# A change to a kernel

A Trainium2 kernel in raw Bass. Each change is traced through the code before it is run; then its result is given, and at the end why.

## The inputs

From the reference program:

~~~python
D_MODEL = 1024
BATCH = 1
SEQ = 512
DEPTH = 2
GRID_W = 64
CTX_LEN = 256
N_MOD = 6
LN_EPS = 1e-6
DEEPNORM_ALPHA = (2 * DEPTH) ** 0.25
DEEPNORM_BETA = (8 * DEPTH) ** -0.25
MLA_HEADS = 8
MLA_Q_RANK = 384
MLA_KV_RANK = 256
MLA_NOPE = 64
MLA_ROPE = 32
MLA_V = 64
MLA_SCALE = (MLA_NOPE + MLA_ROPE) ** -0.5
ROPE_BASE = 10000.0
ATTN_BLOCK = 128
GLA_HEADS = 4
GLA_DK = 64
GLA_DV = 128
GLA_GATE_RANK = 16
GLA_TAU = 16.0
GLA_CHUNK = 64
EV_WIDTHS = (MLA_Q_RANK, MLA_KV_RANK, MLA_ROPE,
             GLA_HEADS * GLA_DK, GLA_HEADS * GLA_DK, GLA_HEADS * GLA_DV, GLA_HEADS * GLA_DV,
             GLA_GATE_RANK, GLA_GATE_RANK)
EV_SPLITS = tuple(sum(EV_WIDTHS[:i + 1]) for i in range(len(EV_WIDTHS) - 1))
EV_IN = sum(EV_WIDTHS)
MIX_OUT = MLA_HEADS * MLA_V + GLA_HEADS * GLA_DV
RG_WIDTH = 1280
RG_BLOCKS = 10
RG_BW = RG_WIDTH // RG_BLOCKS
RG_CONV = 4
RG_CONV_LEFT = 2
RG_C = 8.0
PEER_HEADS = 8
PEER_NK = 128
PEER_N = PEER_NK * PEER_NK
PEER_TOPK = 16
~~~

The reference program's inputs, by name, type and shape:

~~~text
x: float32 [1, 512, 1024]
c: float32 [1, 1024]
ctx: float32 [1, 256, 1024]
c_ctx: float32 [1024]
mod_w: float32 [2, 1024, 6144]
mod_b: float32 [2, 6144]
ln_g: float32 [2, 2, 1024]
ln_b: float32 [2, 2, 1024]
ev_w_in: float32 [1, 1024, 2240]
ev_q_norm: float32 [1, 384]
ev_kv_norm: float32 [1, 256]
ev_w_uq: float32 [1, 384, 768]
ev_w_ukv: float32 [1, 256, 1024]
ev_gla_wa2: float32 [1, 2, 16, 256]
ev_gla_ba: float32 [1, 2, 256]
ev_gla_norm: float32 [1, 512]
ev_w_out: float32 [1, 1024, 1024]
od_w_in: float32 [1, 1024, 2560]
od_conv_w: float32 [1, 4, 1280]
od_conv_b: float32 [1, 1280]
od_gate_w: float32 [1, 2, 2, 10, 128, 128]
od_gate_b: float32 [1, 2, 2, 1280]
od_lambda: float32 [1, 2, 1280]
od_w_out: float32 [1, 1280, 1024]
peer_wq: float32 [2, 1024, 2048]
peer_k1: float32 [2, 128, 128]
peer_k2: float32 [2, 128, 128]
peer_u: float32 [2, 16384, 1024]
peer_v: float32 [2, 16384, 1024]
~~~

## The kernel

This version passes the check below. Parts that the changes do not touch are left out, as marked.

~~~python
from contextlib import ExitStack, contextmanager
from itertools import count
import numpy as np
import concourse.bass as bass
from concourse import mybir
F32 = mybir.dt.float32
F16 = mybir.dt.float16
I32 = mybir.dt.int32
U32 = mybir.dt.uint32
ALU = mybir.AluOpType
ACT = mybir.ActivationFunctionType
AX = mybir.AxisListType
P = 128
D = 1024
KD = D // P
SEQ, CTX = 512, 256
TOK = CTX + SEQ
TILES = TOK // P
CTX_TILES = CTX // P
N_MOD = 6
# ... lines 21 to 32 left out
PH, PK, PTOP = 8, 128, 16
# ... lines 34 to 42 left out
class InOrder:
    def __init__(self, eng, sem):
        self.eng, self.sem, self.n, self.base = eng, sem, 0, 0
    def start(self, i, per):
        self.base, self.n = i * per, 0
    def mark(self, ins):
        self.n += 1
        ins.then_inc(self.sem, 1)
    def wait(self):
        self.eng.wait_ge(self.sem, self.base + self.n)
# ... lines 53 to 57 left out
def modulation_vectors(nc, io, mods, ones, H, ident):
    LOADS = 2 * N_MOD
    with ExitStack() as c:
        sb = lambda n, s: c.enter_context(nc.sbuf_tensor(n, s, F32))
# ... lines 62 to 65 left out
        with signals(nc, "cond_in", "bias_in", "silu_done", "rows_done", "stored", "rows_in",
# ... lines 67 to 70 left out
            with nc.Block() as block:
                @block.sync
                def _(sp):
# ... lines 74 to 82 left out
                    sp.dma_start(mods, rows[:, :]).then_inc(stored, 16)
                    sp.wait_ge(stored, 16)
                @block.scalar
                def _(act):
# ... lines 87 to 89 left out
                    act.dma_start(H[:, 0:CTX_TILES, :], io["ctx"].rearrange("(t p) d -> p t d", p=P)).then_inc(rows_in, 16)
                    act.dma_start(H[:, CTX_TILES:TILES, :], io["x"].rearrange("(t p) d -> p t d", p=P)).then_inc(rows_in, 16)
                    act.dma_start(ident[:, :], io["ident"]).then_inc(rows_in, 16)
# ... lines 93 to 119 left out
def modulate_columns(nc, mods, H, hh, hl, ident, layer, shift, first_tile, tag):
    o_sh, o_sc = (layer * N_MOD + shift) * D, (layer * N_MOD + shift + 1) * D
    tiles = list(range(first_tile, TILES))
    with ExitStack() as c:
# ... lines 124 to 126 left out
        with signals(nc, "vec_in", "scaled", "modulated", "turned", "high_done", "low_done") as (
                vec_in, scaled, modulated, turned, high_done, low_done):
            with nc.Block() as block:
                @block.sync
                def _(sp):
                    for v in range(2):
                        sp.dma_start(vec[:, 2 * v, :], row_to_all(mods[v, o_sh:o_sh + D], D)).then_inc(vec_in, 16)
                        sp.dma_start(vec[:, 2 * v + 1, :], row_to_all(mods[v, o_sc:o_sc + D], D)).then_inc(vec_in, 16)
# ... lines 135 to 163 left out
                def _(act):
                    for i, t in enumerate(tiles):
                        act.wait_ge(turned, i + 1)
                        nc.scalar.activation(hh[:, :, i * P:i * P + P], pt[i % 2][:, :, :], ACT.Copy).then_inc(high_done, 1)
def three_products(high, low, by_high, by_low):
    return (high, by_high), (high, by_low), (low, by_high)
def project_l0(nc, io, hh, hl, PT, V):
    with ExitStack() as c:
        sb = lambda n, s, d=F32: c.enter_context(nc.sbuf_tensor(n, s, d))
# ... lines 173 to 179 left out
        ps = [c.enter_context(nc.psum_tensor(f"pps{j}", [P, 1024], F32)) for j in range(2)]
# ... lines 181 to 246 left out
        sb = lambda n, s: c.enter_context(nc.sbuf_tensor(n, s, F32))
# ... lines 248 to 293 left out
def attention(nc, io, PT, MIX, ident):
    PAIRS = HEADS // 2
    with ExitStack() as c:
        sb = lambda n, s: c.enter_context(nc.sbuf_tensor(n, s, F32))
# ... lines 298 to 306 left out
        ps = lambda n, s: c.enter_context(nc.psum_tensor(n, s, F32))
        A = [ps(f"at_A{j}", [P, 1024]) for j in range(2)]
# ... lines 309 to 314 left out
        with signals(nc, *names) as (cs_in, w_in0, w_in1, proj_done, qkv_copied, roped, score, maxed, exped,
# ... lines 316 to 318 left out
            with nc.Block() as block:
# ... lines 320 to 379 left out
                def _(act):
# ... lines 381 to 384 left out
                    with act.Fori(0, PAIRS) as it:
                        for j in range(2):
                            h6 = it * 12 + 6 * j
                            act.wait_ge(proj_done, it * 2 + (j + 1))
                            nc.scalar.activation(q[j][0:64, :], A[0][0:64, 0:TOK], ACT.Copy).then_inc(qkv_copied, 1)
                            nc.scalar.activation(k[j][0:64, :], A[1][0:64, 0:TOK], ACT.Copy).then_inc(qkv_copied, 1)
# ... lines 391 to 451 left out
        sb = lambda n, s: c.enter_context(nc.sbuf_tensor(f"{n}{p}", s, F32))
# ... lines 453 to 538 left out
def gla_states(nc, V, ident, p, g):
    with ExitStack() as c:
# ... lines 541 to 544 left out
        kw, S, dec = g["kw"], g["S"], g["dec"]
        with signals(nc, "turned", "copied", "update_done", "state_done", "own") as (turned, copied, update_done, state_done, own):
            with nc.Block() as block:
# ... lines 548 to 573 left out
                def _(dve):
                    step = InOrder(dve, own)
                    for d in range(2):
# ... lines 577 to 579 left out
                        for ch, nxt in zip(order[1:], order[2:]):
                            ins = nc.vector.scalar_tensor_tensor(S[:, d, nxt, :], S[:, d, ch, :], dec[:, d, ch:ch + 1], slot(ch),
# ... lines 582 to 588 left out
        qe, ke, qs, S, sc = g["qe"], g["ke"], g["qs"], g["S"], g["sc"]
# ... lines 590 to 634 left out
        sb = lambda n, s: c.enter_context(nc.sbuf_tensor(n, s, F32))
# ... lines 636 to 673 left out
def gla(nc, io, PT, V, MIX, ident, ones):
    with ExitStack() as c:
        sb = lambda n, s, d=F32: c.enter_context(nc.sbuf_tensor(n, s, d))
# ... lines 677 to 682 left out
             "S": sb("g_S", [P, 2, CHUNKS, GDV]),
# ... lines 684 to 698 left out
        for p in range(GH // 2):
            gla_decays(nc, io, PT, p, g)
            gla_states(nc, V, ident, p, g)
            gla_outputs(nc, V, MIX, keep, p, g)
    gla_norm_gate(nc, io, PT, MIX, ones)
def project_and_norm(nc, io, mods, H, src, w_name, tiles, layer, which, tag, after=None, out=None):
    n = len(tiles)
    if after:
        hh, hl, ident, next_layer, shift, HS = after
        rows_of = lambda i: HS if HS is not None and i == n - 1 else tmp[i % 2]
    o_gate = (layer * N_MOD + 2 + 3 * which) * D
    row = 2 * layer + which
    YB = 3
    nk = src.shape[1] if w_name else 0
    with ExitStack() as c:
        sb = lambda n, s: c.enter_context(nc.sbuf_tensor(f"{tag}_{n}", s, F32))
# ... lines 715 to 720 left out
        ps = [c.enter_context(nc.psum_tensor(f"{tag}_ps{j}", [P, D], F32)) for j in range(2)]
        if after:
            mvec = sb("mvec", [P, 4, D])
            tmp = [sb(f"tmp{j}", [P, D]) for j in range(2)]
            pt = [c.enter_context(nc.psum_tensor(f"{tag}_pt{j}", [P, KD, P], F32)) for j in range(2)]
        with signals(nc, "mvec_in", "shifting", "modulated", "turned", "high_done", "low_done", "vec_in", "prod", "read", "var_done", "rooted", "eps_set", "scaled", "normed", "own", "pown", "stored",
                     *[f"w_in{k}" for k in range(nk)]) as (
                mvec_in, shifting, modulated, turned, high_done, low_done, vec_in, prod, read, var_done, rooted, eps_set, scaled, normed, own, pown, stored, *w_in):
            with nc.Block() as block:
                @block.sync
                def _(sp):
# ... lines 732 to 734 left out
                    for v in range(2):
                        sp.dma_start(vec[:, v, :], row_to_all(mods[v, o_gate:o_gate + D], D)).then_inc(vec_in, 16)
                    sp.dma_start(vec[:, 2, :], row_to_all(io["ln_g"][row], D)).then_inc(vec_in, 16)
                    sp.dma_start(vec[:, 3, :], row_to_all(io["ln_b"][row], D)).then_inc(vec_in, 16)
                    if after:
                        for v in range(2):
                            for x in range(2):
                                o = (next_layer * N_MOD + shift + x) * D
                                sp.dma_start(mvec[:, 2 * v + x, :], row_to_all(mods[v, o:o + D], D)).then_inc(mvec_in, 16)
                    if out is not None:
                        rows = out.rearrange("(t p) d -> p t d", p=P)
                        for i, t in enumerate(tiles):
                            sp.wait_ge(normed, i + 1)
                            sp.dma_start(rows[:, i, :], H[:, t, :]).then_inc(stored, 16)
                        sp.wait_ge(stored, 16 * n)
                @block.tensor
                def _(pe):
# ... lines 752 to 761 left out
                    def turn(i):
# ... lines 763 to 765 left out
                        for k in range(KD):
                            last = nc.tensor.transpose(pt[i % 2][:, k, :], rows_of(i)[:, k * P:k * P + P], ident[:, :])
# ... lines 768 to 774 left out
                def _(act):
                    def high(i):
                        act.wait_ge(turned, i + 1)
                        nc.scalar.activation(hh[:, :, i * P:i * P + P], pt[i % 2][:, :, :], ACT.Copy).then_inc(high_done, 1)
# ... lines 779 to 786 left out
                def _(dve):
# ... lines 788 to 792 left out
                    def gather(i):
# ... lines 794 to 801 left out
                        nc.vector.tensor_tensor(yi[:, :], f, vec[:, 1 if t < CTX_TILES else 0, :], ALU.mult).then_inc(read, 1)
                        dve.wait_ge(read, i + 1)
                        step(nc.vector.scalar_tensor_tensor(yi[:, :], H[:, t, :], ALPHA, yi[:, :], ALU.mult, ALU.add))
                        for h in range(2):
                            step.mark(nc.vector.bn_stats(stats[:, i % YB, h, :], yi[:, h * 512:h * 512 + 512]))
# ... lines 807 to 813 left out
                    def modulate(i):
                        t = tiles[i]
                        v = 1 if t < CTX_TILES else 0
# ... lines 817 to 819 left out
                        nc.vector.scalar_tensor_tensor(rows_of(i)[:, :], mvec[:, 2 * v + 1, :], 1.0, H[:, t, :],
# ... lines 821 to 823 left out
                    def low(i):
                        dve.wait_ge(high_done, i + 1)
                        nc.vector.tensor_tensor(hl[:, :, i * P:i * P + P], pt[i % 2][:, :, :], hh[:, :, i * P:i * P + P],
# ... lines 827 to 837 left out
                def _(pool):
                    step = InOrder(pool, pown)
                    pool.wait_ge(vec_in, 64)
                    for i, t in enumerate(tiles):
                        pool.wait_ge(scaled, i + 1)
                        step(nc.gpsimd.tensor_tensor(y[i % YB][:, :], y[i % YB][:, :], vec[:, 2, :], ALU.mult))
                        nc.gpsimd.tensor_tensor(H[:, t, :], y[i % YB][:, :], vec[:, 3, :], ALU.add).then_inc(normed, 1)
def peer_scores(nc, io, hh, hl, scores, layer, first_tile):
# ... lines 846 to 848 left out
    nt = TILES - first_tile
    with ExitStack() as c:
        w = [c.enter_context(nc.sbuf_tensor(f"sc_w{j}{layer}", [P, KD, P], F32)) for j in range(2)]
        wh = [c.enter_context(nc.sbuf_tensor(f"sc_wh{j}{layer}", [P, KD, P], F16)) for j in range(2)]
        wl = [c.enter_context(nc.sbuf_tensor(f"sc_wl{j}{layer}", [P, KD, P], F16)) for j in range(2)]
# ... lines 854 to 856 left out
        so = [c.enter_context(nc.sbuf_tensor(f"sc_so{j}{layer}", [P, nt, P], F32)) for j in range(2)]
        Q = [c.enter_context(nc.psum_tensor(f"sc_Q{j}{layer}", [P, 1024], F32)) for j in range(2)]
        S = [c.enter_context(nc.psum_tensor(f"sc_S{j}{layer}", [P, 8, P], F32)) for j in range(2)]
        with signals(nc, "keys_in", "w_in0", "w_in1", "q_prod", "q_copied", "s_prod", "s_copied", "stored0", "stored1",
# ... lines 861 to 863 left out
            with nc.Block() as block:
                @block.sync
                def _(sp):
                    sp.dma_start(keys[:, :, :], io["peer_keys"][layer]).then_inc(keys_in, 16)
                    with sp.Fori(0, N // 2) as it:
# ... lines 869 to 872 left out
                def _(pool):
# ... lines 874 to 877 left out
                    with pool.Fori(0, N // 2) as it:
# ... lines 879 to 885 left out
                def _(pe):
                    pe.sem_inc(q_prod, 2)
                    pe.wait_ge(keys_in, 16)
                    with pe.Fori(0, N // 2) as it:
                        for j in range(2):
                            pe.wait_ge(w_cut, it * 2 + (j + 3))
                            pe.wait_ge(q_copied, it * 2 + (j + 1))
                            for a, n in spans:
                                for k in range(KD):
                                    for x, (lhs, rhs) in enumerate(three_products(wh, wl, hh, hl)):
# ... lines 896 to 898 left out
                        for j in range(2):
                            pe.wait_ge(q_copied, it * 2 + (j + 3))
                            pe.wait_ge(s_copied, it * 2 + (j + 1))
                            for t in range(nt):
# ... lines 903 to 905 left out
                def _(act):
# ... lines 907 to 909 left out
                    with act.Fori(0, N // 2) as it:
                        for j in range(2):
                            act.wait_ge(q_prod, it * 2 + (j + 3))
                            act.wait_ge(s_prod, it * 2 + (j + 1))
                            nc.scalar.activation(qT[j][:, 0:nt * P], Q[j][:, 0:nt * P], ACT.Copy).then_inc(q_copied, 1)
# ... lines 915 to 921 left out
                def _(dve):
# ... lines 923 to 925 left out
                    with dve.Fori(0, PH) as h:
                        for j in range(2):
                            dve.wait_ge(s_prod, h * 2 + (j + 3))
                            dve.wait_ge(stored[j], h * 16 + 16)
                            nc.vector.tensor_copy(so[j][:, :, :], S[j][:, 0:nt, :]).then_inc(s_copied, 1)
RECTS = ((0, 1, 16), (1, 4, 8), (4, 8, 4), (8, 16, 1))
CAND = sum((a1 - a0) * nb for a0, a1, nb in RECTS)
def choose_and_activate(nc, io, ident, hh, hl, scores, gates, acts, chosen_rows, chosen_gates, layer, first_tile, sparse, full):
    c0 = first_tile * P
# ... lines 935 to 949 stand in the diff
        uh = [sb(f"uh{b}", [P, KD, P], F16) for b in range(2)]
        ul = [sb(f"ul{b}", [P, KD, P], F16) for b in range(2)]
        ga = [sb(f"ga{b}", [P, NT]) for b in range(2)]
        s = sb("s", [P, 2 * PH, P])
        s2 = sb("s2", [P, 2 * PH, P])
        top = sb("top", [P, PH, 2, PTOP])
        ti = sb("ti", [P, PH, 2, PTOP], U32)
        cand = sb("cand", [P, PH, CAND])
        cand2 = sb("cand2", [P, PH, CAND])
        tif = sb("tif", [P, 2, PH, PTOP])
        pick = tif[:, 0, :, :]
        ci = sb("ci", [P, PH, CAND])
        best = sb("best", [P, PH, PTOP])
        pos = sb("pos", [P, PH, PTOP], U32)
        posf = sb("posf", [P, PH, PTOP])
        match = sb("match", [P, PTOP, CAND])
        whole = sb("whole", [P, 3, PH, PTOP], I32)
        ex = sb("ex", [P, PH, PTOP])
# ... lines 968 to 974 stand in the diff
        high = sb("high", [P, P], F16)
# ... lines 976 to 984 stand in the diff
        with signals(nc, *names) as (
                u_in0, u_in1, act_stored0, act_stored1, u_high, u_cut, first_done, gelu_done, iota_in, score_in, s_read,
                shifted, exped, chosen, turned, cols_done, hot_done, prod, read, gate_stored, own, gown, pown):
            u_in, act_stored = (u_in0, u_in1), (act_stored0, act_stored1)
            u_src = io["peer_u"][layer]
            def schedule(eng, chunk, begin, midway, choose, step_of, store):
                def gates_of(n):
                    with eng.Fori(0, TURNS) as k:
                        done = 0
                        for e in range(E):
                            while done * E < beside * (e + 1):
                                chunk(n * (CT // 2) + k * (beside // 2) + (ahead // 2 + done // 2), done % 2)
                                done += 1
                            step_of(n, k, e)
                def choices_of(n, last):
# ... lines 1000 to 1008 stand in the diff
                            midway(n)
                    choose(n)
                choices_of(0, None)
                with eng.Fori(0, nt - 1) as n:
                    begin(n)
                    gates_of(n)
                    choices_of(n + 1, n)
                if sparse:
                    begin(nt - 1)
                gates_of(nt - 1)
                for x in range(tail):
                    if x % 2 == 0 and x // 2 < PARTS:
                        store(nt - 1, x // 2)
                    chunk((CT * nt + x) // 2, x % 2)
                    if sparse and x == tail // 2:
                        midway(nt)
            with nc.Block() as block:
                @block.sync
                def _(sp):
                    sp.dma_start(iota32[:, :], io["iota"]).then_inc(iota_in, 16)
                    with sp.Fori(0, PCH // 2) as k:
# ... lines 1030 to 1033 left out
                def _(pool):
                    pool.sem_inc(u_cut, 2)
                    with pool.Fori(0, PCH // 2) as k:
# ... lines 1037 to 1041 left out
                def _(pe):
                    def chunk(m, b):
                        pe.wait_ge(u_cut, m * 2 + (b + 3))
                        pe.wait_ge(gelu_done, m * 2 + (b + 1))
                        for k in range(KD):
                            for x, (lhs, rhs) in enumerate(three_products(uh, ul, hh, hl)):
                                for a, w in spans:
                                    last = nc.tensor.matmul(A[b][:, a:a + w], lhs[b][:, k, :], rhs[:, k, a:a + w],
                                                            start=(k == 0 and x == 0), stop=(k == KD - 1 and x == 2))
                        last.then_inc(first_done, 1)
                    def choose(n):
                        pe.wait_ge(chosen, n + 1)
                        pe.wait_ge(read, n * STEPS + 2)
                        for x in range(3):
                            last = nc.tensor.transpose(T[:, x, :], sel[:, x, :, :].rearrange("p h k -> p (h k)"), ident[:, :])
                        last.then_inc(turned, 1)
                    def gate_step(n, k, e):
# ... lines 1059 to 1061 left out
                        for x in range(B):
                            for part in range(1, PARTS_OF):
                                last = nc.tensor.matmul(G[j][:, x, :], hot[j][:, x, part, :], hot[j][:, x, 0, :],
# ... lines 1065 to 1068 left out
                    schedule(pe, chunk, nothing, nothing, choose, gate_step, nothing)
                @block.scalar
                def _(act):
# ... lines 1072 to 1074 left out
                    def chunk(m, b):
                        if not (isinstance(m, int) and 2 * m + b == PCH - 1):
                            cast(m + b, 1 - b)
                        act.wait_ge(first_done, m * 2 + (b + 3))
                        act.wait_ge(act_stored[b], m * 16 + 16)
                        nc.scalar.activation(ga[b][:, :], A[b][:, 0:NT], ACT.Gelu).then_inc(gelu_done, 1)
                        act.wait_ge(gelu_done, m * 2 + (b + 3))
                        act.dma_start(acts[bass.ds(m * 2 + b, 1), :, 0:NT].rearrange("o p t -> p (o t)"), ga[b][:, :]).then_inc(act_stored[b], 16)
# ... lines 1083 to 1088 left out
                    def gate_step(n, k, e):
                        if e == 0:
                            act.wait_ge(gate_stored, n * (16 * PARTS) + 16)
                        act.wait_ge(prod, n * STEPS + k * E + (e + 3))
                        nc.scalar.activation(stage[:, :, bass.ds(k * (E * B) + e * B, B)], G[e % 2][:, :, :].rearrange("p x i -> p i x"),
                                             ACT.Copy).then_inc(read, 1)
                    def store(n, part):
                        act.wait_ge(read, n * STEPS + (STEPS + 2))
                        rows = slice(part * (P // PARTS), (part + 1) * (P // PARTS))
# ... lines 1098 to 1105 left out
                    schedule(act, chunk, load_scores, exponentials, lambda n: None, gate_step, store)
                    for b in range(2):
                        act.wait_ge(act_stored[b], 8 * PCH + 16)
                    act.wait_ge(gate_stored, 16 * PARTS * nt + 16)
                @block.vector
                def _(dve):
                    step = InOrder(dve, own)
                    gstep = InOrder(dve, gown)
                    def settle():
                        step.wait()
                        step.mark(nc.vector.memset(tick[:, :], 0.0))
                    def best16(src, rest, values, places):
                        n = len(src)
                        for x in range(n):
                            step.mark(nc.vector.max(values[x][:, 0:8], src[x]))
                        settle()
                        for x in range(n):
                            step.mark(nc.vector.max_index(places[x][:, 0:8], values[x][:, 0:8], src[x]))
                            step.mark(nc.vector.match_replace(rest[x], values[x][:, 0:8], src[x], -3.0e38))
                        settle()
                        for x in range(n):
                            step.mark(nc.vector.max(values[x][:, 8:16], rest[x]))
                        settle()
                        for x in range(n):
                            step.mark(nc.vector.max_index(places[x][:, 8:16], values[x][:, 8:16], rest[x]))
                        settle()
                    def choices(n, gathered=False):
                        step.start(n, CHOICE_STEPS)
                        dve.wait_ge(score_in, n * 16 + 16)
                        step.mark(nc.vector.memset(tick[:, :], 0.0))
# ... lines 1136 to 1139 left out
                        step.mark(nc.vector.tensor_scalar(tif[:, 0, :, :], ti[:, :, 0, :], float(PK), None, ALU.mult))
                        step(nc.vector.tensor_copy(tif[:, 1, :, :], ti[:, :, 1, :]))
                        at = 0
                        for a0, a1, nb in RECTS:
# ... lines 1144 to 1147 left out
                            step.mark(nc.vector.tensor_tensor(grid(cand), first(top[:, :, 0, :]), second(top[:, :, 1, :]), ALU.add))
                            step.mark(nc.vector.tensor_tensor(grid(ci), first(tif[:, 0, :, :]), second(tif[:, 1, :, :]), ALU.add))
                            at += (a1 - a0) * nb
                        settle()
                        heads = range(PH)
                        best16([cand[:, h, :] for h in heads], [cand2[:, h, :] for h in heads],
                               [best[:, h, :] for h in heads], [pos[:, h, :] for h in heads])
                        nc.vector.tensor_tensor(ex[:, :, :], best[:, :, :], best[:, :, 0:1].broadcast_to([P, PH, PTOP]),
                                                ALU.subtract).then_inc(shifted, 1)
# ... lines 1157 to 1163 stand in the diff
                            nc.vector.tensor_copy(chosen_rows[:, :], pick.rearrange("p h k -> p (h k)"))
                        step(nc.vector.tensor_copy(whole[:, 0, :, :], pick))
                        step.mark(nc.vector.tensor_scalar(whole[:, 1, :, :], whole[:, 0, :, :], 7, None, ALU.logical_shift_right))
                        step(nc.vector.tensor_scalar(whole[:, 2, :, :], whole[:, 0, :, :], PK - 1, None, ALU.bitwise_and))
                        step(nc.vector.tensor_copy(sel[:, 0:2, :, :], whole[:, 1:3, :, :]))
                        dve.wait_ge(exped, n + 1)
                        step(nc.vector.tensor_reduce(sm[:, :, 0], ex[:, :, :], AX.X, ALU.add))
                        step(nc.vector.reciprocal(sm[:, :, 1], sm[:, :, 0]))
                        shares = chosen_gates[:, :].rearrange("p (h k) -> p h k", h=PH) if gathered else sel[:, 2, :, :]
                        step(nc.vector.tensor_tensor(shares, ex[:, :, :], sm[:, :, 1:2].broadcast_to([P, PH, PTOP]), ALU.mult))
                        dve.sem_inc(chosen, 1)
                        assert step.n == CHOICE_STEPS, step.n
# ... lines 1176 to 1182 stand in the diff
                        if not full:
                            dve.wait_ge(cols_done, n * 2 + 1)
                            gstep.base, gstep.n = n * (STEPS + 1) + 1, 0
                            gstep(nc.vector.tensor_copy(high[:, :], cols[:, 2, :]))
                            nc.vector.tensor_tensor(cols[:, 3, :], cols[:, 2, :], high[:, :], ALU.subtract).then_inc(cols_done, 1)
                        with dve.Fori(0, TURNS) as k:
                            if full:
                                gstep.base, gstep.n = n * STEPS + k * E + 1, 0
                            else:
                                gstep.base, gstep.n = n * (STEPS + 1) + k * E + 2, 0
                            for e in range(E):
                                j = e % 2
                                dve.wait_ge(prod, n * STEPS + k * E + (e + 1))
                                if e == 0:
                                    dve.wait_ge(cols_done, n + 1 if full else n * 2 + 2)
# ... lines 1198 to 1208 stand in the diff
                        gates_of(n)
                        choices(n + 1)
                    gates_of(nt - 1)
                    if sparse:
                        choices(nt, True)
CHOICE_STEPS = 1 + (5 * 2 * PH + 4) + 2 + (2 * 4 + 1) + (5 * PH + 4) + 1 + PH * PTOP + 4 + 3
def combine_experts(nc, io, gates, acts, ACC, layer, first_tile):
    c0 = first_tile * P
    NT = TOK - c0
# ... lines 1218 to 1222 left out
    assert 2 * NP % BANKS == 0
    with ExitStack() as c:
        sb = lambda n, s, d=F32: c.enter_context(nc.sbuf_tensor(f"ex_{n}{layer}", s, d))
        vr = [sb(f"vr{b}", [P, D]) for b in range(GC)]
        gr = [sb(f"gr{b}", [P, NT]) for b in range(GC)]
        ar = [sb(f"ar{b}", [P, NT]) for b in range(GC)]
        vh = [sb(f"vh{b}", [P, GC, D], F16) for b in range(2)]
        vl = [sb(f"vl{b}", [P, GC, D], F16) for b in range(2)]
        wh = [sb(f"wh{b}", [P, GC, NT], F16) for b in range(2)]
        wl = [sb(f"wl{b}", [P, GC, NT], F16) for b in range(2)]
        R = [c.enter_context(nc.psum_tensor(f"ex_R{b}{layer}", [P, 512], F32)) for b in range(BANKS)]
        names = ["second_done", "v_cut", "w_cut", "added", "cleared", "v_high", "w_high", "weighed"] + [f"{x}_in{b}" for x in "vga" for b in range(GC)]
        with signals(nc, *names) as sems:
# ... lines 1236 to 1238 left out
            with nc.Block() as block:
                @block.sync
                def _(sp):
                    with sp.Fori(0, NG) as g:
                        for x in range(GC):
# ... lines 1244 to 1246 left out
                            sp.dma_start(ar[x][:, :], acts[bass.ds(s, 1), :, 0:NT].rearrange("o p t -> p (o t)")).then_inc(a_in[x], 16)
# ... lines 1248 to 1250 left out
                def _(pool):
                    pool.sem_inc(v_cut, 4)
                    with pool.Fori(0, NG // 2) as it:
# ... lines 1254 to 1259 left out
                def _(act):
                    with act.Fori(0, NG // 2) as it:
# ... lines 1262 to 1269 left out
                def _(pe):
                    pe.sem_inc(second_done, 2 * NP)
                    with pe.Fori(0, NG // 2) as it:
# ... lines 1273 to 1284 left out
                def _(dve):
# ... lines 1286 to 1305 left out
                    with dve.Fori(0, NG // 2 - 1) as it:
# ... lines 1307 to 1313 left out
def combine_with_gathers(nc, io, gates, acts, chosen_rows, chosen_gates, HS, ACC, layer, first_tile):
    c0 = first_tile * P
    NT = TOK - c0 - P
# ... lines 1317 to 1322 left out
    assert 2 * NP % BANKS == 0
# ... lines 1324 to 1327 left out
    with ExitStack() as c:
        sb = lambda n, s, d=F32: c.enter_context(nc.sbuf_tensor(f"ex_{n}{layer}", s, d))
        vr = [sb(f"vr{b}", [P, D]) for b in range(GC)]
        gr = [sb(f"gr{b}", [P, NT]) for b in range(GC)]
        ar = [sb(f"ar{b}", [P, NT]) for b in range(GC)]
        vh = [sb(f"vh{b}", [P, GC, D], F16) for b in range(2)]
        vl = [sb(f"vl{b}", [P, GC, D], F16) for b in range(2)]
        wh = [sb(f"wh{b}", [P, GC, NT], F16) for b in range(2)]
        wl = [sb(f"wl{b}", [P, GC, NT], F16) for b in range(2)]
# ... lines 1337 to 1341 left out
        R = [c.enter_context(nc.psum_tensor(f"ex_R{b}{layer}", [P, 512], F32)) for b in range(BANKS)]
        hp = c.enter_context(nc.psum_tensor(f"ex_hp{layer}", [P, D], F32))
        sum_ps = c.enter_context(nc.psum_tensor(f"ex_sum{layer}", [P, D], F32))
# ... lines 1345 to 1347 left out
        with signals(nc, *names) as sems:
# ... lines 1349 to 1353 left out
            with nc.Block() as block:
                @block.sync
                def _(sp):
                    with sp.Fori(0, NG) as g:
                        for x in range(GC):
                            s = g * GC + x
                            sp.wait_ge(w_cut, s + 1)
                            sp.dma_start(gr[x][:, :], gates[bass.ds(s, 1), :, c0:c0 + NT].rearrange("o p t -> p (o t)")).then_inc(g_in[x], 16)
                            sp.dma_start(ar[x][:, :], acts[bass.ds(s, 1), :, 0:NT].rearrange("o p t -> p (o t)")).then_inc(a_in[x], 16)
# ... lines 1363 to 1365 left out
                def _(pool):
# ... lines 1367 to 1392 left out
                    with pool.Fori(0, NG // 2 - 1) as it:
# ... lines 1394 to 1397 left out
                def _(act):
                    act.wait_ge(rows_ready, 1)
                    nc.scalar.activation(hp[:, :], HS[:, :], ACT.Copy).then_inc(rows_ready, 1)
# ... lines 1401 to 1411 left out
                    with act.Fori(0, NG // 2 - 1) as it:
# ... lines 1413 to 1423 left out
                def _(pe):
                    pe.sem_inc(second_done, 2 * NP)
                    with pe.Fori(0, NG // 2) as it:
# ... lines 1427 to 1504 left out
        sb = lambda n: c.enter_context(nc.sbuf_tensor(f"dr_{n}", [P, RG_N, 2], F32))
# ... lines 1506 to 1535 left out
def rglru(nc, io, hh, hl, MIX, rates):
    ZC, ZX = RG_LEFT, RG_LEFT + CTX + (RG_CONV - 1 - RG_LEFT) + RG_LEFT
    ZN = ZX + SEQ + (RG_CONV - 1 - RG_LEFT)
    with ExitStack() as c:
        sb = lambda n, s: c.enter_context(nc.sbuf_tensor(f"rg_{n}", s, F32))
        wp = [sb(f"wp{j}", [P, 2, KD, P]) for j in range(2)]
        ph, pl = ([c.enter_context(nc.sbuf_tensor(f"rg_{n}{j}", [P, 2, KD, P], F16)) for j in range(2)] for n in ("ph", "pl"))
# ... lines 1543 to 1551 left out
        ps = lambda n, s: c.enter_context(nc.psum_tensor(f"rg_{n}", s, F32))
        B = ps("B", [P, 512])
        Z = ps("Z", [P, 1024])
        G = [ps(f"G{g}", [P, 1024]) for g in range(2)]
        with signals(nc, "wp_in0", "wp_in1", "wg_in0", "wg_in1", "proj", "copied", "conv", "gate", "sig", "decayed",
# ... lines 1557 to 1559 left out
            def loop(eng, near, far, branch):
                near(0, 0)
                branch(0, 0)
                with eng.Fori(0, RG_N // 2 - 1) as it:
# ... lines 1564 to 1570 left out
            with nc.Block() as block:
                @block.sync
                def _(sp):
# ... lines 1574 to 1582 left out
                    with sp.Fori(1, RG_N // 2) as it:
# ... lines 1584 to 1589 left out
                def _(pool):
# ... lines 1591 to 1594 left out
                    with pool.Fori(0, RG_N // 2) as it:
                        step.base, step.n = it * 4 + 1, 0
                        for j in range(2):
                            pool.wait_ge(wp_in[j], it * 16 + 16)
                            pool.wait_ge(branch_done, it * 2 + (j + 1))
                            for b in range(2):
                                step(nc.gpsimd.tensor_tensor(ph[j][:, b], wp[j][:, b], zeros, ALU.add))
                                ins = nc.gpsimd.tensor_tensor(pl[j][:, b], wp[j][:, b], ph[j][:, b], ALU.subtract)
                            ins.then_inc(wp_cut, 1)
                @block.tensor
                def _(pe):
                    def project(out, b, j, s, n):
                        for k in range(KD):
                            for x, (lhs, rhs) in enumerate(three_products(ph, pl, hh, hl)):
# ... lines 1609 to 1616 left out
                    def branch(m, j):
                        pe.wait_ge(copied, m * 4 + (2 * j + 2))
                        project(B[:, :], 0, j, CTX, SEQ).then_inc(branch_done, 1)
# ... lines 1620 to 1634 left out
                def _(act):
                    step = InOrder(act, aown)
                    def near(m, j):
                        act.wait_ge(proj, m * 4 + (2 * j + 2))
                        step.mark(nc.scalar.activation(z[j][:, ZC:ZC + CTX], Z[:, 0:CTX], ACT.Copy))
                        nc.scalar.activation(z[j][:, ZX:ZX + SEQ], Z[:, CTX:TOK], ACT.Copy).then_inc(copied, 1)
                    def branch(m, j):
                        act.wait_ge(branch_done, m * 2 + (j + 3))
                        act.wait_ge(y_done, m * 2 + (j + 1))
                        nc.scalar.activation(gb[j][:, :], B[:, :], ACT.Gelu).then_inc(copied, 1)
# ... lines 1645 to 1664 left out
                def _(dve):
# ... lines 1666 to 1668 left out
                    def near(m, j):
# ... lines 1670 to 1675 left out
                        for o, s, n in segs:
                            s -= RG_LEFT
                            step.mark(nc.vector.tensor_scalar(cv[j][:, o:o + n], z[j][:, s:s + n], cn[j][:, 4:5], cn[j][:, 8:9],
                                                              ALU.mult, ALU.add))
                        for tap in range(1, RG_CONV):
                            step.wait()
                            for o, s, n in segs:
                                s += tap - RG_LEFT
                                ins = nc.vector.scalar_tensor_tensor(cv[j][:, o:o + n], z[j][:, s:s + n], cn[j][:, 4 + tap:5 + tap],
                                                                     cv[j][:, o:o + n], ALU.mult, ALU.add)
                                if tap < RG_CONV - 1 or o == 0:
                                    step.mark(ins)
                        ins.then_inc(conv, 1)
                        assert step.n == NEAR, step.n
                    def far(m, j, following):
# ... lines 1691 to 1694 left out
                        for d in range(2):
                            dve.wait_ge(sig, m * 8 + (4 * j + 2 * d + 3))
                            step.mark(nc.vector.tensor_tensor(i[j][d][:, :], i[j][d][:, :], cv[j][:, :], ALU.mult))
# ... lines 1698 to 1702 left out
                        for d in range(2):
                            dve.wait_ge(rooted, m * 4 + (2 * j + d + 1))
                            step(nc.vector.tensor_tensor(i[j][d][:, :], i[j][d][:, :], t[j][d][:, :], ALU.mult))
                            if d == 0:
                                step.mark(nc.vector.tensor_tensor_scan(h[0][:, :], a[j][0][:, :], i[j][0][:, :], 0.0, ALU.mult, ALU.add))
# ... lines 1708 to 1717 left out
                        assert step.n == FAR, step.n
                        dve.sem_inc(y_done, 1)
                    step.mark(nc.vector.memset(z[0][:, :], 0.0))
                    step.mark(nc.vector.memset(z[1][:, :], 0.0))
# ... lines 1722 to 1725 left out
def peer(nc, io, mods, dram, H, HS, hh, hl, ident, layer, first_tile, sparse, full, after=None, out=None):
    scores, gates, acts = dram
    peer_scores(nc, io, hh, hl, scores, layer, first_tile)
    with ExitStack() as c:
        chosen_rows = c.enter_context(nc.sbuf_tensor(f"chosen_rows{layer}", [P, PH * PTOP], I32)) if sparse else None
        chosen_gates = c.enter_context(nc.sbuf_tensor(f"chosen_gates{layer}", [P, PH * PTOP], F32)) if sparse else None
        choose_and_activate(nc, io, ident, hh, hl, scores, gates, acts, chosen_rows, chosen_gates, layer, first_tile, sparse, full)
        ACC = c.enter_context(nc.sbuf_tensor(f"ACC{layer}", [P, TILES, D], F32))
        if sparse:
            combine_with_gathers(nc, io, gates, acts, chosen_rows, chosen_gates, HS, ACC, layer, first_tile)
        else:
            combine_experts(nc, io, gates, acts, ACC, layer, first_tile)
        project_and_norm(nc, io, mods, H, ACC, None, list(range(first_tile, TILES)), layer, 1, f"n{layer}p", after, out)
def build(nc, io, out):
    with ExitStack() as c:
        sb = lambda n, s: c.enter_context(nc.sbuf_tensor(n, s, F32))
        H = sb("H", [P, TILES, D])
        HS = sb("HS", [P, D])
        ident = sb("ident", [P, P])
        ones = sb("ones", [P, P])
        hh, hl = (c.enter_context(nc.sbuf_tensor(n, [P, KD, TOK], F16)) for n in ("hh", "hl"))
        mods = nc.dram_tensor("mods", [2, 2 * N_MOD * D], F32, kind="Internal").ap()
        scores = nc.dram_tensor("scores", [TILES, P, 2 * PH * P], F32, kind="Internal").ap()
        gates = nc.dram_tensor("gates", [P, P, TOK], F32, kind="Internal").ap()
        acts = nc.dram_tensor("acts", [PCH, P, TOK], F32, kind="Internal").ap()
        dram = (scores, gates, acts)
        modulation_vectors(nc, io, mods, ones, H, ident)
        modulate_columns(nc, mods, H, hh, hl, ident, 0, 0, 0, "m0")
        with nc.sbuf_tensor("MIX", [P, KD, TOK], F32) as MIX:
            with nc.sbuf_tensor("PT", [P, N_PROJ, TOK], F32) as PT, nc.sbuf_tensor("V", [P, TILES, GH * GDV], F32) as V:
                project_l0(nc, io, hh, hl, PT, V)
                latent_norms(nc, io, PT, ones)
                attention(nc, io, PT, MIX, ident)
                gla(nc, io, PT, V, MIX, ident, ones)
            project_and_norm(nc, io, mods, H, MIX, "ev_w_out", list(range(TILES)), 0, 0, "n0", (hh, hl, ident, 0, 3, HS))
        peer(nc, io, mods, dram, H, HS, hh, hl, ident, 0, 0, True, False, (hh, hl, ident, 1, 0, None))
        with nc.sbuf_tensor("MIX1", [P, RG_N, SEQ], F32) as MIX:
            with nc.sbuf_tensor("rates", [P, RG_N, 13], F32) as rates:
# ... lines 1764 to 1770 stand in the diff
    row = np.repeat(np.arange(SEQ // 64, dtype=np.float32), 64)
    col = np.tile(np.arange(64, dtype=np.float32), SEQ // 64)
    ang = np.concatenate([row[:, None] * inv, col[:, None] * inv], axis=-1).astype(np.float32)
    cos, sin = np.cos(ang).T, np.sin(ang).T
    rope = np.zeros((64, TOK), np.float32)
    rope[0:32, :CTX] = 1.0
# ... lines 1777 to 1795 left out
    give("iota", np.broadcast_to(np.arange(P, dtype=np.float32), (P, P)))
# ... lines 1797 to 1799 left out
    for layer in range(DEPTH):
# ... lines 1801 to 1809 left out
def kernel(**inputs):
# ... lines 1811 to 1814 left out
    arrays, io = {}, {}
# ... lines 1816 to 1818 left out
        io[name] = nc.dram_tensor("in_" + name, x.shape, mybir.dt.from_np(x.dtype), kind="ExternalInput").ap()
# ... lines 1820 to 1823 left out
    give("ident", np.eye(P, dtype=np.float32))
# ... lines 1825 to 1842 left out
~~~

## The check

Each version is built for the chip and then run in the instruction-level simulator with its race detector on. The run must end, and the outputs must be finite and agree with the reference within bounds. A version can fail by a data race, a semaphore race, a deadlock, NaN or inf, wrong values, a read of memory that it has not written, or a refusal by the build. The simulator fills memory that was never written with NaN and refuses most reads of bytes that still belong to an earlier tile.

## Change 1, to the kernel above

~~~diff
--- before.py
+++ after.py
@@ -935,15 +935,16 @@
     NT = TOK - c0 - (P if sparse else 0)
     nt = NT // P
     spans = [(a, min(512, NT - a)) for a in range(0, NT, 512)]
-    B = 8
+    B = 8 if NT <= 512 else 4
     STEPS = P // B
     TURNS = 2
     E = STEPS // TURNS
-    ahead, beside = {6: (8, 6), 5: (12, 6), 4: (12, 8), 3: (20, 10)}[nt]
+    ahead, beside = {6: (8, 6), 5: (12, 6), 4: (14, 8), 3: (20, 10)}[nt]
     CT = ahead + TURNS * beside
     tail = PCH - CT * nt
     PARTS = 4
-    assert tail >= 2 * PARTS and tail % 2 == ahead % 4 == beside % 2 == 0
+    pairs = (ahead // 2 - ahead // 4, ahead // 4)
+    assert tail >= 2 * PARTS and tail % 2 == ahead % 2 == beside % 2 == 0
     with ExitStack() as c:
         sb = lambda n, s, d=F32: c.enter_context(nc.sbuf_tensor(f"ca_{n}{layer}", s, d))
         ur = [sb(f"ur{b}", [P, KD, P]) for b in range(2)]
@@ -968,7 +969,6 @@
         sm = sb("sm", [P, PH, 2])
         tick = sb("tick", [1, 1])
         sel = sb("sel", [P, 3, PH, PTOP])
-        iota = sb("iota", [P, P], F16)
         PARTS_OF = 2 if full else 3
         cols = sb("cols", [P, PARTS_OF + 1, P])
         iota32 = sb("iota32", [P, P])
@@ -976,9 +976,11 @@
         cur = [sb(f"cur{j}", [P, PARTS_OF + 1, B]) for j in range(2)]
         hot = [sb(f"hot{j}", [P, B, PARTS_OF, P], F32 if full else F16) for j in range(2)]
         stage = sb("stage", [P, P, P])
-        A = [c.enter_context(nc.psum_tensor(f"ca_A{b}{layer}", [P, 1024], F32)) for b in range(2)]
+        A = [c.enter_context(nc.psum_tensor(f"ca_A{b}{layer}", [P, 512 if NT <= 512 else 1024], F32)) for b in range(2)]
         G = [c.enter_context(nc.psum_tensor(f"ca_G{j}{layer}", [P, B, P], F32)) for j in range(2)]
         T = G[0][:, 0:3, :]
+        row_ps = c.enter_context(nc.psum_tensor(f"ca_row{layer}", [P, P], F32))
+        row = row_ps[:, :]
         names = ("u_in0", "u_in1", "act_stored0", "act_stored1", "u_high", "u_cut", "first_done", "gelu_done", "iota_in", "score_in", "s_read",
                  "shifted", "exped", "chosen", "turned", "cols_done", "hot_done", "prod", "read", "gate_stored",
                  "own", "gown", "pown")
@@ -1000,9 +1002,9 @@
                     for half in range(2):
                         if last is not None:
                             store(last, 2 * half)
-                        with eng.Fori(0, ahead // 4) as k:
+                        with eng.Fori(0, pairs[half]) as k:
                             for j in range(2):
-                                chunk(n * (CT // 2) + k + half * (ahead // 4), j)
+                                chunk(n * (CT // 2) + k + half * pairs[0], j)
                         if last is not None:
                             store(last, 2 * half + 1)
                         if half == 0:
@@ -1157,7 +1159,7 @@
                         step(nc.vector.tensor_copy(posf[:, :, :], pos[:, :, :]))
                         for h in range(PH):
                             for k in range(PTOP):
-                                step.mark(nc.vector.scalar_tensor_tensor(match[:, k, :], iota[:, 0:CAND], posf[:, h, k:k + 1], ci[:, h, :],
+                                step.mark(nc.vector.scalar_tensor_tensor(match[:, k, :], row[:, 0:CAND], posf[:, h, k:k + 1], ci[:, h, :],
                                                                          ALU.is_equal, ALU.mult, accum_out=pick[:, h, k:k + 1]))
                             step.wait()
                         if gathered:
@@ -1176,7 +1178,7 @@
                     dve.sem_inc(hot_done, 2)
                     dve.sem_inc(prod, 2)
                     dve.wait_ge(iota_in, 16)
-                    gstep(nc.vector.tensor_copy(iota[:, :], iota32[:, :]))
+                    gstep(nc.vector.tensor_copy(row, iota32[:, :]))
                     def gates_of(n):
                         dve.wait_ge(turned, n + 1)
                         nc.vector.tensor_copy(cols[:, 0:3, :], T).then_inc(cols_done, 1)
@@ -1198,11 +1200,10 @@
                                 gstep(nc.vector.tensor_copy(cur[j][:, :, :], cols[:, :, bass.ds(k * (E * B) + e * B, B)]))
                                 for x in range(B):
                                     w = lambda row: cur[j][:, row, x:x + 1]
-                                    row = iota32 if full else iota
-                                    nc.vector.tensor_scalar(hot[j][:, x, 0, :], row[:, :], w(0), None, ALU.is_equal)
-                                    last = nc.vector.tensor_scalar(hot[j][:, x, 1, :], row[:, :], w(1), w(2), ALU.is_equal, ALU.mult)
+                                    nc.vector.tensor_scalar(hot[j][:, x, 0, :], row, w(0), None, ALU.is_equal)
+                                    last = nc.vector.tensor_scalar(hot[j][:, x, 1, :], row, w(1), w(2), ALU.is_equal, ALU.mult)
                                     if not full:
-                                        last = nc.vector.tensor_scalar(hot[j][:, x, 2, :], row[:, :], w(1), w(3), ALU.is_equal, ALU.mult)
+                                        last = nc.vector.tensor_scalar(hot[j][:, x, 2, :], row, w(1), w(3), ALU.is_equal, ALU.mult)
                                 last.then_inc(hot_done, 1)
                     choices(0)
                     with dve.Fori(0, nt - 1) as n:
@@ -1764,7 +1765,7 @@
                 decay_rates(nc, io, rates)
                 rglru(nc, io, hh, hl, MIX, rates)
             project_and_norm(nc, io, mods, H, MIX, "od_w_out", list(range(CTX_TILES, TILES)), 1, 0, "n1", (hh, hl, ident, 1, 3, HS))
-        peer(nc, io, mods, dram, H, HS, hh, hl, ident, 1, CTX_TILES, False, True, out=out)
+        peer(nc, io, mods, dram, H, HS, hh, hl, ident, 1, CTX_TILES, False, False, out=out)
 def more_inputs(give, a, k_major, swap):
     n_freq = ROPE // 4
     inv = np.power(np.float32(10000.0), -np.arange(n_freq, dtype=np.float32) / np.float32(n_freq)).astype(np.float32)
~~~

### Trace

1. The diff by hunk.
   - Hunk 1: `B` becomes 4 when NT > 512; for nt=4, `ahead` goes 12→14; `pairs` is new; the assert is loosened to `ahead % 2`.
   - Hunk 2: the SBUF tile `iota` (F16) goes.
   - Hunk 3: `A` narrows to 512 columns when NT ≤ 512; a PSUM tensor `ca_row{layer}` [P,P] F32 is added, with AP `row`.
   - Hunk 4: the chunk loops run `pairs[half]` trips with offset `half * pairs[0]`.
   - Hunk 5: `match` reads `row[:, 0:CAND]`.
   - Hunk 6: `row` is written from `iota32`.
   - Hunk 7: the one-hot builds read `row`.
   - Hunk 8: layer 1 is called with full=False.

2. Sizes per call. Layer 0: first_tile 0, sparse, NT=768-128=640, nt=5, so B=4, STEPS=32, E=16. Layer 1: first_tile 2, NT=512, nt=4, so B=8, STEPS=16, E=8. PCH is set on a line left out; with 16384 experts in chunks of 128 it is 128. Layer 0: CT=12+12=24, tail=128-120=8. Layer 1: CT=14+16=30, tail=128-120=8. The assert asks for tail ≥ 8 and even: both satisfy it, exactly.

3. Does each chunk run once and in order? Layer 1 has pairs=(7-3, 3)=(4,3). Tile 0: half 0 gives m=0..3, half 1 gives m=4..6, 14 chunks in all. `gates_of` then uses m = n*15 + k*4 + (7 + done//2): k=0 gives 7..10, k=1 gives 11..14. Tile 1 starts at 15. Tile 3 ends at 45+14=59. The tail gives (120+x)//2 = 60..63 with b=x%2. Every pair is visited once, with no gap. Layer 0 has pairs=(3,3): m=0..5, then 6..8, then 9..11, next tile at 12; the tail is again 60..63.

4. Does the inner `while done * E < beside * (e + 1)` reach `beside`? Layer 0: e=0 issues chunk 0 (0<6), e=2 issues chunk 1 (16<18), e=5 chunk 2 (32<36), e=8 chunk 3 (48<54), e=10 chunk 4 (64<66), e=13 chunk 5 (80<84); 6 issued and the parity alternates. Layer 1: 8 steps, 8 chunks. PE and ACT run the same `schedule`, so waits such as `first_done, m*2+(b+3)` meet the same sequence on both. The last-chunk test `2 * m + b == PCH - 1` hits m=63, b=1, integers in the tail, so `cast` never asks for chunk 128.

5. Are all four parts of the last tile stored? The tail calls `store(nt-1, x//2)` at x=0,2,4,6, four calls with tail=8. For sparse, `midway(nt)` comes at x=4, still inside the tail. ACT's closing wait `16 * PARTS * nt + 16` is therefore reachable as before.

6. PSUM space. Layer 0: A 2×4 KiB, G 2×(4·128·4 = 2 KiB), row 0.5 KiB in a bank of its own: 7 banks. Layer 1: A 2×2 KiB, G 2×4 KiB, row 0.5 KiB in a bank of its own: 7 banks. The limit is 16 KiB, 8 banks. `row` follows whole-bank tensors and lies at 12 KiB, in a bank nobody else uses. Layer 0's `T = G[0][:, 0:3, :]` fits since B=4 ≥ 3. Matmul spans in A are (0,512),(512,128) for layer 0 and (0,512) for layer 1, each within one bank. Each G block x takes 512 bytes and never crosses a bank.

7. Could a bank be touched by two engines at once? The Trainium skill's PSUM page makes any two engines in one bank × quadrant an error, reads included. `row` is written and read only by VectorE. G[0] and G[1] are single separate banks in layer 0, so ACT evacuating one while PE fills the other is apart. In G, each x's group finishes its parts before the next x starts, so a start that clears the bank's bits costs nothing; the start flags themselves are on lines left out.

8. Are the new operands legal? The write `nc.vector.tensor_copy(row, iota32[:, :])` is F32 into PSUM, the 4-byte dtype that page requires. `scalar_tensor_tensor` has in0 from PSUM and in1 `ci` in SBUF; the page permits one tensor input from PSUM and excludes pointer scalars from that count. `tensor_scalar` reads `row` from PSUM, scalars `cur` from SBUF, and writes `hot` in SBUF. CAND=16+24+16+8=64, inside 128 columns.

9. Is `row` written before it is read? `dve.wait_ge(iota_in, 16)` then `gstep(...)` precede `choices(0)`. The body of `InOrder.__call__` is left out, but its uses, set beside `mark` and `wait`, make it mark and wait: gown reaches 1. Nothing rewrites `row` later. No printed line still names the removed `iota`; the lambda's parameter `row` only shadows the AP within the lambda, and `w(0)` still selects a row of `cur`.

10. The counts under full=False in layer 1. gown: 1 from the copy; tile 0's `high` copy makes 2 (base 1, n=1); turn 0 base 2, steps 3..10; turn 1 base 10, steps 11..18; tile 1 base 17+1=18. That matches. In layer 0, tile 1 base is 33+1=34, after 2+32=34. cols_done: T copy raises it to 1, the subtraction to 2; the wait is `n*2+2`. Tile 1 waits for 3, then 4. `prod` starts at 2, so step s waits s+1, meaning step s-2 has left `hot[j]`; with E even, j=e%2 stays consistent over turns.

11. Does T's reuse of G[0] hold with 32 steps? `choose` waits `read ≥ n*STEPS + 2`: for n=1 that is 34, and with the initial 2 implied by the store's `n*STEPS + (STEPS+2)` every evacuation of tile 0 is done. DVE reads T after `turned`, and builds hot afterwards; PE cannot do the new tile's first gate product without that hot. `stage` columns k*64 + e*B cover 128 in both layers.

12. Values. Layer 1's gate weights now go as an F16 high part (`w(2)`) plus the remainder (`w(3)`), where part 1's F16 rounding equals `high`. The sum recovers about 2^-22 of the share, with an absolute floor near 2^-25. One-hot values and indices to 127 are exact in F16. No later routing depends on layer 1. That error is negligible.

13. SBUF shrinks: layer 1 hot goes 16→12 KiB, `cols` grows 512 bytes, `cur` 64 bytes, `iota` frees 256 bytes; layer 0 hot halves.

14. Forecast: no fault is found. The riskiest new access is VectorE's repeated read of `row` from PSUM beside PE and ACT; its separate bank and the `gstep` before `choices(0)` close it. The remaining risk sits in left-out lines of the PE gate step. A pass is expected.

Verdict before the run: it passes the check (chance of passing: 89 in 100).

### Result

The version passed the check. It also gave the right result on a Trainium2 chip.

## Why change 1 passed

A near version failed with a data race:

~~~text
PsumBankConflict: PSUM bank conflict (core 0): PE WRITE(ca_A00) and the earlier DVE WRITE(ca_A00) both use PSUM bank 1, partitions 0-31, and nothing orders them: the earlier instruction is DVE instruction #542 and engine PE is only synchronized with DVE instructions through #541.
Prior Instruction I-6201 : DVE TensorCopy wait:S[iota_in_15]>=16 out=[dt.float32@ca_A00_set+896:[[1024, 128], [1, 128]]] in=[dt.float32@ca_iota320_set:[[128, 128], [1, 128]]]  update:S[gown_15]++1
[cut]
~~~

From that version to this one:

~~~diff
--- before.py
+++ after.py
@@ -936,5 +936,5 @@
     nt = NT // P
     spans = [(a, min(512, NT - a)) for a in range(0, NT, 512)]
-    B = 8
+    B = 8 if NT <= 512 else 4
     STEPS = P // B
     TURNS = 2
@@ -977,8 +977,9 @@
         hot = [sb(f"hot{j}", [P, B, PARTS_OF, P], F32 if full else F16) for j in range(2)]
         stage = sb("stage", [P, P, P])
-        A = [c.enter_context(nc.psum_tensor(f"ca_A{b}{layer}", [P, 1024], F32)) for b in range(2)]
+        A = [c.enter_context(nc.psum_tensor(f"ca_A{b}{layer}", [P, 512 if NT <= 512 else 1024], F32)) for b in range(2)]
         G = [c.enter_context(nc.psum_tensor(f"ca_G{j}{layer}", [P, B, P], F32)) for j in range(2)]
         T = G[0][:, 0:3, :]
-        row = A[0][:, 1024 - P:1024]
+        row_ps = c.enter_context(nc.psum_tensor(f"ca_row{layer}", [P, P], F32))
+        row = row_ps[:, :]
         names = ("u_in0", "u_in1", "act_stored0", "act_stored1", "u_high", "u_cut", "first_done", "gelu_done", "iota_in", "score_in", "s_read",
                  "shifted", "exped", "chosen", "turned", "cols_done", "hot_done", "prod", "read", "gate_stored",
~~~

The easiest place to break is the bank under `row`. VectorE writes it once with `gstep(nc.vector.tensor_copy(row, iota32[:, :]))` and reads it through every `match` and one-hot build, while TensorE fills `A` and `G` beside it.

The line that keeps this right is `row_ps = c.enter_context(nc.psum_tensor(f"ca_row{layer}", [P, P], F32))`. It gives `row` its own bank, after 12 KiB of whole-bank tensors in either layer. The narrower `A` for NT ≤ 512 and `B = 8 if NT <= 512 else 4` make room: with 1024-column `A` and B = 8, the four tensors fill all 16 KiB.

The near version had `row = A[0][:, 1024 - P:1024]`. The message shows that copy at `ca_A00_set+896`, in bank 1. Layer 0's spans are (0, 512) and (512, 128), so the second chunk matmul writes columns 512 to 639 of `A[0]`, in the same bank, likely the PE access named. The columns are disjoint, and PE was synchronized with DVE only through #541, not the copy #542.

The deciding rule, in the PSUM page of the Trainium skill and in the message, is that unordered accesses by two engines to one bank and quadrant conflict whatever the columns. Later VectorE reads of `row` would likely have met it too (not run).

The trace in hindsight. The forecast was right. Steps 6 and 7 decided it: the `ca_row` bank starts at 12 KiB in both layers, 8+4 KiB in layer 0 and 4+8 KiB in layer 1, and only VectorE touches it.



Step 2 inferred PCH = 128 from a line left out. Step 9 inferred what `InOrder` does when called. Steps 7, 10 and 11 rested on left-out PE lines for the start flags, the increments of `prod` and the wait for `hot`. The pass settles these for the simulator, and the chip run separately gave the right result.

To carry over. When a constant read by VectorE moves into PSUM, check by bank and quadrant rather than by column which other engines read or write there, and whether a wait orders them. Then add up the banks in every shape the function is called with.
